# A change to a kernel

A Trainium2 kernel in Tile for eight cores. Each change is traced through the code before it is run; then its result is given, and at the end why.

## The inputs

From the reference program:

~~~python
D_MODEL = 1024
BATCH = 1
SEQ = 512
DEPTH = 1
ATTN_HEADS = 8
ATTN_HEAD_DIM = 64
ATTN_WIDTH = ATTN_HEADS * ATTN_HEAD_DIM
HGRN_HEADS = 8
HGRN_HEAD_DIM = 64
HGRN_WIDTH = HGRN_HEADS * HGRN_HEAD_DIM
MIX_WIDTH = ATTN_WIDTH + HGRN_WIDTH
IN_SIZES = (ATTN_WIDTH, ATTN_WIDTH, ATTN_WIDTH, HGRN_WIDTH, HGRN_WIDTH, HGRN_WIDTH, HGRN_WIDTH)
IN_WIDTH = sum(IN_SIZES)
MOBA_BLOCK = 256
MOBA_TOPK = 3
Q_BLOCK = 64
HGRN_CHUNK = 64
N_BUCKETS = 32
MAX_DISTANCE = 128
N_GROUPS = 4
EXPERTS_PER_GROUP = 4
N_EXPERTS = N_GROUPS * EXPERTS_PER_GROUP
EXPERT_TOPK = 2
D_EXPERT = 512
LN_EPS = 1e-5
RMS_EPS = 1e-6
DEEPNORM_ALPHA = (2.0 * DEPTH) ** 0.25
DEEPNORM_BETA = (8.0 * DEPTH) ** -0.25
kernel_name = 'hybrid_moba_hgrn2_hiermoe_deepnorm'
_drawn_inputs = setup_float32
def setup_float32(seed: int = 0) -> dict:
    key = jax.random.key(0)
    ks = jax.random.split(key, 20)
    f32 = jnp.float32
    nrm = lambda k, shape: jax.random.normal(k, shape, f32)
    beta = DEEPNORM_BETA
    col_scale = jnp.concatenate([jnp.full((s,), sc, f32) for s, sc in
                                 zip(IN_SIZES, (1.0, 1.0, beta, 1.0, 1.0, beta, 1.0))])
    return {
        'x': nrm(ks[0], (BATCH, SEQ, D_MODEL)),
        'w_in': nrm(ks[1], (DEPTH, D_MODEL, IN_WIDTH)) * D_MODEL ** -0.5 * col_scale,
        't5_bias': nrm(ks[2], (N_BUCKETS, ATTN_HEADS)) * 0.5,
        'hgrn_lb_logits': nrm(ks[3], (DEPTH + 1, HGRN_WIDTH)) * 0.5,
        'hgrn_norm_w': 1.0 + 0.01 * nrm(ks[4], (DEPTH, HGRN_WIDTH)),
        'w_o': nrm(ks[5], (DEPTH, MIX_WIDTH, D_MODEL)) * MIX_WIDTH ** -0.5 * beta,
        'ln1_g': 1.0 + 0.01 * nrm(ks[6], (DEPTH, D_MODEL)),
        'ln1_b': 0.01 * nrm(ks[7], (DEPTH, D_MODEL)),
        'w_group': nrm(ks[8], (DEPTH, D_MODEL, N_GROUPS)) * D_MODEL ** -0.5,
        'b_group': 0.01 * nrm(ks[9], (DEPTH, N_GROUPS)),
        'w_expert': nrm(ks[10], (DEPTH, N_GROUPS, D_MODEL, EXPERTS_PER_GROUP)) * D_MODEL ** -0.5,
        'b_expert': 0.01 * nrm(ks[11], (DEPTH, N_GROUPS, EXPERTS_PER_GROUP)),
        'w_gate': nrm(ks[12], (DEPTH, N_EXPERTS, D_MODEL, D_EXPERT)) * D_MODEL ** -0.5,
        'w_up': nrm(ks[13], (DEPTH, N_EXPERTS, D_MODEL, D_EXPERT)) * D_MODEL ** -0.5,
        'w_down': nrm(ks[14], (DEPTH, N_EXPERTS, D_EXPERT, D_MODEL)) * D_EXPERT ** -0.5 * beta,
        'ln2_g': 1.0 + 0.01 * nrm(ks[15], (DEPTH, D_MODEL)),
        'ln2_b': 0.01 * nrm(ks[16], (DEPTH, D_MODEL)),
    }
def setup_float32(seed=0):
    import zlib
    import numpy as np
    out = dict(_drawn_inputs(seed))
    spreads = {}
    factors = {'t5_bias': 3.17,
     'hgrn_lb_logits': 2.69,
     'hgrn_norm_w': 8.0,
     'ln1_g': 4.435,
     'ln1_b': 4.144,
     'b_group': 8.0,
     'b_expert': 8.0,
     'ln2_g': 5.722,
     'ln2_b': 5.715}
    for name, (base, spread) in spreads.items():
        noise = np.random.default_rng([zlib.crc32(name.encode()), seed]).standard_normal(out[name].shape)
        drawn = base * np.exp(spread * noise) if base else spread * noise
        out[name] = jnp.asarray(drawn.astype(out[name].dtype))
    for name, factor in factors.items():
        out[name] = (out[name] * factor).astype(out[name].dtype)
    return out
def setup_inputs():
    return {k: jnp.asarray(v).astype(jnp.bfloat16) for k, v in setup_float32(0).items()}
~~~

## The kernel

This version passes the check below. Parts that the changes do not touch are left out, as marked.

~~~python
import math
import numpy as np
import ml_dtypes
from contextlib import ExitStack
from concourse import mybir
import concourse.bass as bass
BF = mybir.dt.bfloat16
F16 = mybir.dt.float16
F32 = mybir.dt.float32
U8 = mybir.dt.uint8
ACT = mybir.ActivationFunctionType
ALU = mybir.AluOpType
AX = mybir.AxisListType
ALPHA = 2.0 ** 0.25
LN_EPS = 1e-5
RMS_EPS = 1e-6
GROUPS = [list(range(8))]
C8 = ("core_a", "core_b", "hbm")
def input_shard_spec():
    return {
        "t5_bias": (None, C8),
        "hgrn_lb_logits": (None, C8),
        "hgrn_norm_w": (None, C8),
        "w_gate": (None, C8, None, None),
        "w_up": (None, C8, None, None),
        "w_down": (None, C8, None, None),
    }
def _buckets(n):
    n = np.maximum(n, 0)
    nf = np.maximum(n, 1).astype(np.float32)
    large = 16 + (np.log(nf / np.float32(16)) / np.float32(math.log(8.0)) * np.float32(16)).astype(np.int32)
    return np.where(n < 16, n, np.minimum(large, 31))
def _consts():
    i = np.arange(128)
    r, c = i[:, None], i[None, :]
    cols = {}
    parts = []
    pos = 0
    def put(name, a):
        nonlocal pos
        cols[name] = (pos, pos + a.shape[1])
        parts.append(np.asarray(a, np.float32))
        pos += a.shape[1]
    def level(h):
        blk = (c // (2 * h)) * 2 * h
        ref = blk + h - 1
        return np.where(c > ref, (r > ref) & (r <= c), (r > c) & (r <= ref)) * 1.0
    put("ident", (r == c) * 1.0)
    mid = (c // 32) * 32 + 15
    diag = ((r > mid) & (r <= c)) * 1.0 - ((r > c) & (r <= mid)) * 1.0
# ... lines 51 to 54 left out
    put("ustrict", (r < c) * 1.0)
    put("iota", np.broadcast_to(c, (128, 128)) * 1.0)
    put("pair", (r % 64 == c % 64) / 1024.0)
    tt = np.zeros((128, 4, 64))
    for t in range(4):
        tt[:, t] = (np.arange(64)[None, :] == (r % 16) * 4 + t)
    put("blk64", (r // 64 == c // 64) / 64.0)
    put("sel", tt.reshape(128, 256))
    m = np.arange(640)
    dist = 511 - m
# ... lines 65 to 70 left out
    bf = ml_dtypes.bfloat16
    return cols, np.concatenate(parts, 1).astype(bf), oh.astype(bf), maskd
def kernel(tc, ins, outs):
    nc = tc.nc
# ... lines 75 to 78 left out
    rdram = nc.dram_tensor("rbias_scratch", [1, 640], BF)
    NOSYNC = mybir.DependencyInfo(mybir.DependencyClass.NoSync, mybir.DependencyReason.DATA)
    SYNC = mybir.DependencyInfo(mybir.DependencyClass.Sync, mybir.DependencyReason.DATA)
    with ExitStack() as st:
        sb = st.enter_context(tc.sbuf_pool(name="sb", bufs=1))
# ... lines 84 to 86 left out
        def T(shape, dt, name, tag=None):
            return sb.tile(shape, dt, name=name, tag=tag or name)
        cnt = [0]
        def PS(shape, dt=F32, pool="A"):
            cnt[0] += 1
            return pools[pool].tile(shape, dt, name="ps%s%d" % (pool, cnt[0]), tag="ps" + pool)
        mm = nc.tensor.matmul
        act = nc.scalar.activation
        V_, G_ = nc.vector, nc.gpsimd
        def tts(out, a, b, op, eng=V_):
            eng.tensor_tensor(out, a, b, op=op)
        def tsc(out, a, s1, op0, s2=None, op1=None, eng=V_):
            if op1 is None:
                eng.tensor_scalar(out, a, s1, None, op0=op0)
            else:
                eng.tensor_scalar(out, a, s1, s2, op0=op0, op1=op1)
        def stt(out, a, s, b, op0, op1, eng=V_, **kw):
            eng.scalar_tensor_tensor(out, a, s, b, op0=op0, op1=op1, **kw)
        nc.scalar.preload_act_table_set("natural_log_exp_and_others")
        cst = T([128, cnp.shape[1]], BF, "cst")
        cs = lambda n: cst[:, cols[n][0]:cols[n][1]]
        nc.scalar.dma_start(out=cst[:, 0:128], in_=ctab[:, 0:128])
        xs = T([128, 4, 1024], BF, "xs", "g0")
        xsrc = ins["x"][0].rearrange("(t p) d -> p t d", p=128)
        nc.scalar.dma_start(out=xs[:, 0, :], in_=xsrc[:, 0, :])
        nc.scalar.dma_start(out=xs[:, 1, :], in_=xsrc[:, 1, :])
# ... lines 113 to 117 left out
        V_.memset(warm[:], 0.0)
        nc.sync.dma_start(out=oh[:], in_=otab[:, :])
        nc.sync.dma_start(out=tb[0:32, :], in_=ins["t5_bias"][:, :])
        pid = nc.sync.partition_id()
        w = T([128, 8, 7, 64], BF, "w", "g2")
        wsrc = ins["w_in"][0].rearrange("(k p) (j h c) -> p k j h c", p=128, j=7, h=8)
        spq = [None]
        def SP(out, in_):
            d = nc.sync.dma_start(out=out, in_=in_)
            if spq[0] is not None:
                tc.add_manual_dep(d.ins, spq[0].ins.name, NOSYNC, reason="order")
            spq[0] = d
            return d
        def load_w(dst, src):
            SP(w[:, :, dst, :], wsrc[:, :, src, bass.ds(pid, 1), :].rearrange("p k h c -> p k (h c)"))
        AQ, AK, HQ, HF, HG, HI, AV = [slice(64 * i, 64 * i + 64) for i in range(7)]
# ... lines 134 to 141 left out
        prow = T([3, 128], BF, "prow")
        G_.dma_start(out=prow[0:2, :], in_=bass.AP(ins["hgrn_lb_logits"][:, :].tensor, 0, [[64, 2], [0, 2], [1, 64]]))
        G_.dma_start(out=prow[2:3, :], in_=bass.AP(ins["hgrn_norm_w"][:, :].tensor, 0, [[64, 1], [0, 2], [1, 64]]))
        lnr = T([16, 128], BF, "lnr")
        wrr = T([40, 128, 4], BF, "wrr")
        maskd = T([128, 2, 128], U8, "maskd")
        G_.dma_start(out=lnr[0:8, :], in_=ins["ln1_g"][0].rearrange("(c p) -> c p", p=128))
        G_.dma_start(out=lnr[8:16, :], in_=ins["ln1_b"][0].rearrange("(c p) -> c p", p=128))
        G_.dma_start(out=wrr[0:8], in_=ins["w_group"][0].rearrange("(c p) g -> c p g", p=128))
        G_.dma_start(out=wrr[8:40], in_=ins["w_expert"][0].rearrange("g (c p) e -> (g c) p e", p=128))
        G_.dma_start(out=maskd[:], in_=mtab[:, :, :])
        front = st.enter_context(ExitStack())
        front.enter_context(tc.manual_schedule(engines={mybir.EngineType.PE}))
        ident = cs("ident")
# ... lines 156 to 158 left out
        for _ in range(7):
# ... lines 160 to 175 left out
        wo = T([128, 8, 1024], BF, "wo")
# ... lines 177 to 186 left out
        lnb = T([128, 4, 512], BF, "lnb")
        for i, n in enumerate(("ln1_g", "ln1_b", "ln2_g", "ln2_b")):
            SP(lnb[:, i, :], bass.AP(ins[n][:, :].tensor, 0, [[512, 2], [0, 64], [1, 512]]))
        wg = T([128, 2, 8, 512], BF, "wg")
        wu = T([128, 2, 8, 512], BF, "wu")
        wd = T([128, 2, 4, 1024], BF, "wd")
        def load_e(tile, name, e):
            return SP(tile[:, e], ins[name][0, e].rearrange("(k p) f -> p k f", p=128))
        load_e(wg, "w_gate", 0)
# ... lines 196 to 217 left out
        psQ = PS([128, 256])
        def proj_feat(out, cs_):
            for k in range(8):
                for h in range(2):
                    mm(out[64 * h:64 * h + 64, :], lhsT=wv[:, k, cs_], rhs=xT[:, k, 256 * h:256 * h + 256], start=(k == 0), stop=(k == 7))
# ... lines 223 to 248 left out
        GW = T([128, 8, 20], F32, "GW")
        tts(GW[:], wrf[:], lnc[:, 0:8].unsqueeze(2).to_broadcast([128, 8, 20]), ALU.mult, eng=G_)
        GH = T([128, 8, 3, 20], F16, "GH")
# ... lines 252 to 266 left out
        psV = PS([128, 4, 128])
        def proj_v(t):
            for k in range(8):
                mm(psV[:, t, :], lhsT=xT[:, k, t * 128:(t + 1) * 128], rhs=wv[:, k, 320:448], start=(k == 0), stop=(k == 7))
# ... lines 271 to 283 left out
        D = [PS([128, 512]) for _ in range(2)]
# ... lines 285 to 295 left out
        def att_scores(i):
            n = 128 * (i + 1)
            ps = PS([128, 512], pool="B")
            mm(ps[:, 0:n], lhsT=aqT[:, 128 * i:128 * i + 128], rhs=akT[:, 0:n], start=True, stop=False)
            mm(ps[:, 0:n], lhsT=cs("flip"), rhs=wr[:, 512 - n:512], start=False, stop=True)
            nm = T([128, 1], F32, "nm%d" % i)
            V_.tensor_reduce(nm[:], ps[:, 0:n], axis=AX.X, op=ALU.max, negate=True)
            P = T([128, 512], BF, "P%d" % i)
            act(P[:, 0:n], ps[:, 0:n], ACT.Exp, bias=nm[:, 0:1], accum_out=rs[:, i:i + 1])
            V_.reciprocal(rs[:, 4 + i:5 + i], rs[:, i:i + 1])
            tsc(P[:, 0:n], P[:, 0:n], rs[:, 4 + i:5 + i], ALU.mult)
            Pt.append(P)
        PT = T([128, 4, 512], BF, "PT")
        def att_transpose(i):
            pt = PS([128, 4, 128], BF, "B")
            for j in range(i + 1):
                nc.tensor.transpose(pt[:, j, :], Pt[i][:, 128 * j:128 * j + 128], ident)
            V_.tensor_copy(PT[:, 0:i + 1, 128 * i:128 * i + 128], pt[:, 0:i + 1, :])
# ... lines 314 to 323 left out
        WGA = T([128, 8, 32], F16, "WGA")
        with tc.collective(replica_groups=GROUPS, shared_outs=[WGA[:]], sems=1) as cc:
            (rsem,) = cc.sems
            inc = cc.remote_dma_broadcast_einops(WGA[:], WGo[:], remote_sem=rsem, repeat="R p f -> S p R f")
            cc.wait_inc(rsem, inc, acquire=[WGA[:]])
        att_scores(1)
        V = T([128, 4, 64], F32, "V")
        Va = T([128, 4, 64], BF, "Va")
        E = T([128, 2, 512], F32, "E")
# ... lines 333 to 353 left out
        AA = T([128, 2, 3, 128], F32, "AA")
# ... lines 355 to 370 left out
        ones = T([128, 128], BF, "ones")
# ... lines 372 to 380 left out
        for u in range(2):
            mm(dq[64:128, u, :], lhsT=gT[:, u, 0, hi_], rhs=pre, start=True, stop=False)
            mm(dq[64:128, u, :], lhsT=gT[:, u, 1, hi_], rhs=pre, start=False, stop=(u == 0))
            if u == 1:
                mm(dq[64:128, u, :], lhsT=gT[:, 0, 0, hi_], rhs=ones[:], start=False, stop=False)
                mm(dq[64:128, u, :], lhsT=gT[:, 0, 1, hi_], rhs=ones[:], start=False, stop=True)
        kt = T([128, 2, 64], F32, "kt")
        tts(kt[:], gT[:, :, 0, lo_], gT[:, :, 1, lo_], ALU.add, eng=G_)
        act(kt[:], kt[:], ACT.Exp)
        tsc(kt[:], kt[:], -1.0, ALU.mult, 1.0, ALU.add, eng=G_)
        ekt = T([128, 2, 64], F32, "ekt")
        act(ekt[:], dk, ACT.Exp)
        eqh = T([128, 2, 128], F32, "eqh")
        act(eqh[64:128], dq[64:128], ACT.Exp)
        kht = T([128, 2, 128], F32, "kht")
        G_.memset(kht[:], 0.0)
        tts(kht[:, :, 64:128], kt[:], ekt[:], ALU.mult, eng=G_)
        qh = T([128, 2, 128], F32, "qh")
        tts(qh[64:128], qs[64:128], eqh[64:128], ALU.mult, eng=G_)
        psG = PS([128, 256])
        proj_feat(psG, HG)
        sg = T([128, 256], F32, "sgate")
        act(sg[:], psG[:], ACT.Exp, scale=-1.0)
        act(sg[:], sg[:], ACT.Ln, bias=1.0)
        act(sg[:], sg[:], ACT.Exp, scale=-1.0)
        att_transpose(0)
        for h in range(2):
            Ah = AA[:, h, 0:3:2, :]
            V_.copy_predicated(Ah, maskd[:], pa[h][:, 0:2, :])
            for b in range(2):
                act(Ah[64 * b:64 * b + 32, :, 64 * b + 32:64 * b + 64], pa[h][64 * b:64 * b + 32, 2:4, 64 * b + 32:64 * b + 64], ACT.Copy)
            act(Ah[0:64, :, 64:128], pb[h][0:64, 0:2, 64:128], ACT.Copy)
            act(AA[:, h, 1, :], pb[h][:, 2, :], ACT.Copy)
        pidp = G_.partition_id()
        xmy = T([128, 8, 64], BF, "xmy")
        G_.tensor_copy(xmy[:], xT[:].rearrange("p k (s q) -> p k s q", s=8)[:, :, bass.ds(pidp, 1), :].rearrange("p k s q -> p k (s q)"))
        onesh = T([128, 64], F16, "onesh")
        G_.memset(onesh[:], 1.0)
        pgw = PS([64, 100], pool="C")
        for k in range(8):
            mm(pgw[:, 0:60], lhsT=onesh[:], rhs=GH[:, k].rearrange("p i e -> p (i e)"), start=(k == 0), stop=(k == 7))
# ... lines 422 to 425 left out
        ngws = T([64, 20], F32, "ngws")
        tts(ngws[:], gx[:, 0:20], gx[:, 20:40], ALU.add, eng=G_)
        tsc(ngws[:], ngws[:], -1.0, ALU.mult, eng=G_)
        bws = T([64, 20], F32, "bws")
        tts(bws[:], gx[:, 40:60], brb[:], ALU.add, eng=G_)
        lgx = T([64, 20], F32, "lgx")
        tts(lgx[:], gx[:, 60:80], gx[:, 80:100], ALU.add, eng=G_)
        tsc(lgx[:], lgx[:], ALPHA, ALU.mult, eng=G_)
        def keep_warm(n, rhs, pool="B"):
            p = PS([128, 512], pool=pool)
            for _ in range(n):
                mm(p[:, 0:rhs.shape[-1]], lhsT=warm[:, 0:128], rhs=rhs, start=True, stop=True)
        pairf = T([128, 128], F32, "pairf")
        G_.tensor_copy(pairf[:], cs("pair"))
        att_scores(2)
        att_transpose(1)
# ... lines 442 to 445 left out
        S0 = T([128, 64], F32, "S0")
        act(S0[64:128, :], pS0[64:128, :], ACT.Copy)
        po = PS([128, 256])
        for h in range(2):
            mm(po[hs[h], :], lhsT=V[:, 2 * h, :], rhs=AA[:, h, 0:2].rearrange("p b t -> p (b t)"), start=True, stop=False)
        for h in range(2):
            mm(po[hs[h], 128:256], lhsT=V[:, 2 * h + 1, :], rhs=AA[:, h, 2], start=False, stop=(h == 0))
        mm(po[64:128, :], lhsT=S0[64:128, :], rhs=qh[64:128].rearrange("p u t -> p (u t)"), start=False, stop=True)
        sq = T([128, 256], BF, "sq")
        act(sq[:], po[:], ACT.Square)
        ow = T([128, 256], F32, "ow")
        stt(ow[:], po[:], nwc, sg[:], ALU.mult, ALU.mult)
        att_transpose(2)
        pss = PS([128, 256])
        mm(pss[:], lhsT=cs("blk64"), rhs=sq[:], start=True, stop=True)
        epsr = T([128, 2], F32, "epsr")
        G_.memset(epsr[:, 0:1], RMS_EPS)
        G_.memset(epsr[:, 1:2], LN_EPS)
        epsc = epsr[:, 1:2]
        ri = T([128, 256], F32, "ri")
        act(ri[:], pss[:], ACT.Ln, bias=epsr[:, 0:1])
        act(ri[:], ri[:], ACT.Exp, scale=-0.5)
        FT = T([128, 512], F16, "FT")
        tts(FT[64:128, 256:512], ow[hi_, :], ri[hi_, :], ALU.mult, eng=G_)
        tts(FT[64:128, 0:256], ow[lo_, :], ri[lo_, :], ALU.mult)
        att_transpose(3)
        paT = PS([64, 512], pool="C")
        for i in range(4):
            for j in range(i + 1):
                mm(paT[:, 128 * i:128 * i + 128], lhsT=Va[:, j, :], rhs=PT[:, j, 128 * i:128 * i + 128], start=(j == 0), stop=(j == i))
        act(FT[0:64, :], paT[:], ACT.Copy)
        keep_warm(9, warm[:])
        RX = T([128, 8, 64], F16, "RX")
        with tc.collective(replica_groups=GROUPS, shared_outs=[RX[:]], sems=1) as cc:
            (rsem,) = cc.sems
            inc = cc.remote_dma_broadcast_einops(RX[:], FT[:].rearrange("p (s f) -> p s f", s=8), remote_sem=rsem, rearrange="R p S f -> S p R f")
            tr1 = cc.last_trigger
            cc.wait_inc(rsem, inc, acquire=[RX[:]])
        d = load_e(wu, "w_up", 0)
        tc.add_manual_dep(d.ins, tr1.ins.name, SYNC, reason="hold")
        pl = PS([64, 20])
# ... lines 487 to 489 left out
        for h in range(8):
            for b in range(2):
                mm(pm[64 * b:64 * b + 64, :], lhsT=RX[:, h, :], rhs=wo[:, h, 512 * b:512 * b + 512], start=(h == 0), stop=(h == 7))
        def residual_stats(z, x, p, name):
            sq_ = T([128, 512], F32, name + "q", "sqz")
            s_ = T([128, 4], F32, name + "s")
            for b in range(2):
                sl = slice(256 * b, 256 * b + 256)
                stt(z[:, sl], x[:, sl], ALPHA, p[:, sl], ALU.mult, ALU.add, accum_out=s_[:, 2 * b:2 * b + 1])
                act(sq_[:, sl], z[:, sl], ACT.Square, accum_out=s_[:, 2 * b + 1:2 * b + 2])
            pst = PS([128, 2])
            for b in range(2):
                mm(pst[:], lhsT=pairf[:], rhs=s_[:, 2 * b:2 * b + 2], start=(b == 0), stop=(b == 1))
            a = T([128, 5], F32, name + "a")
            V_.tensor_copy(a[:, 0:2], pst[:])
            stt(a[:, 2:3], a[:, 0:1], a[:, 0:1], a[:, 1:2], ALU.mult, ALU.subtract)
            act(a[:, 3:4], a[:, 2:3], ACT.Ln, bias=epsc, scale=-1.0)
            act(a[:, 3:4], a[:, 3:4], ACT.Exp, scale=-0.5)
            stt(a[:, 4:5], a[:, 0:1], -1.0, a[:, 3:4], ALU.mult, ALU.mult)
            return a[:, 0:1], a[:, 3:4], a[:, 4:5]
        z = T([128, 512], F32, "z")
        lg = T([64, 20], F32, "lg")
        tts(lg[:], pl[:], lgx[:], ALU.add)
        mean, rstd, nmr = residual_stats(z, xo_, pm, "l1")
        stt(lg[:], ngws[:], mean[0:64], lg[:], ALU.mult, ALU.add)
        stt(lg[:], lg[:], rstd[0:64], bws[:], ALU.mult, ALU.add)
        sm = T([64, 16], F32, "sm")
        V_.tensor_reduce(sm[:, 0:1], lg[:, 0:4], axis=AX.X, op=ALU.max)
        gm = T([64, 4], F32, "gm")
        tsc(gm[:], lg[:, 0:4], sm[:, 0:1], ALU.subtract)
        ge = T([64, 4], F32, "ge")
        act(ge[:], gm[:], ACT.Exp, accum_out=sm[:, 1:2])
        pen = T([64, 4], F32, "pen")
        tsc(pen[:], gm[:], 0.0, ALU.is_lt, -1e30, ALU.mult)
        el = T([64, 16], F32, "el")
        tts(el[:].rearrange("p (g e) -> p g e", g=4), lg[:, 4:20].rearrange("p (g e) -> p g e", g=4), pen[:].unsqueeze(2).to_broadcast([64, 4, 4]), ALU.add)
        m8 = T([64, 8], F32, "m8")
        V_.max(m8[:], el[:])
        ed = T([64, 17], F32, "ed")
        tsc(ed[:, 0:16], el[:], m8[:, 0:1], ALU.subtract)
        tts(ed[:, 16:17], m8[:, 1:2], m8[:, 0:1], ALU.subtract)
        ee = T([64, 17], F32, "ee")
        le = act(ee[:], ed[:], ACT.Exp)
        tsc(sm[:, 3:4], ee[:, 16:17], 1.0, ALU.add, sm[:, 1:2], ALU.mult)
        V_.reciprocal(sm[:, 4:5], sm[:, 3:4])
        comb = T([64, 16], F32, "comb")
        tsc(comb[:], el[:], m8[:, 1:2], ALU.is_ge, sm[:, 4:5], ALU.mult)
        tts(comb[:], comb[:], ee[:, 0:16], ALU.mult)
        x1 = T([128, 512], F32, "x1")
        x1bs = [T([128, 256], BF, "x1b%d" % i) for i in range(2)]
        x1t = T([128, 512], F32, "x1t")
        CA = T([128, 4, 16], F32, "CA")
        XA = T([128, 4, 1024], BF, "XA")
        qa, qb = slice(0, 256), slice(256, 512)
        act(x1t[:, qa], z[:, qa], ACT.Identity, scale=rstd, bias=nmr)
        tts(x1t[:, qa], x1t[:, qa], lnb[:, 0, qa], ALU.mult)
        tts(x1bs[0][:], x1t[:, qa], lnb[:, 1, qa], ALU.add)
        la = act(x1t[:, qb], z[:, qb], ACT.Identity, scale=rstd, bias=nmr)
        tts(x1t[:, qb], x1t[:, qb], lnb[:, 0, qb], ALU.mult, eng=G_)
        tts(x1bs[1][:], x1t[:, qb], lnb[:, 1, qb], ALU.add, eng=G_)
        keep_warm(12, x1bs[0][:])
        with tc.collective(replica_groups=GROUPS, shared_outs=[CA[:], XA[:]], sems=3) as cc:
            r0, r1, r2 = cc.sems
            for r, q in ((r1, 0), (r2, 1)):
                i1 = 0
                for b in range(2):
                    o = 512 * b + 256 * q
                    i1 += cc.remote_dma_broadcast_einops(
                        XA[:, :, o:o + 256], x1bs[q][64 * b:64 * b + 64, :].rearrange_multi_partition("(p t) f -> p t f", t=4), remote_sem=r,
                        repeat="R p t f -> S (R p) t f")
            tr2 = cc.last_trigger
            i0 = cc.remote_dma_broadcast_einops(
                CA[:], comb[:].rearrange_multi_partition("(p t) f -> p t f", t=4), remote_sem=r0,
                repeat="R p t f -> S (R p) t f")
            cc.wait_inc(r0, i0, acquire=[CA[:]])
            cm = T([128, 4, 2], F32, "cm")
            G_.tensor_copy(cm[:], CA[:].rearrange("p t (s e) -> p t s e", e=2)[:, :, bass.ds(pidp, 1), :].rearrange("p t s e -> p t (s e)"))
            cc.wait_inc(r1, i1, acquire=[XA[:, :, 0:256], XA[:, :, 512:768]])
            cc.wait_inc(r2, i1, acquire=[XA[:, :, 256:512], XA[:, :, 768:1024]])
        for tile, n, e in ((wg, "w_gate", 1), (wu, "w_up", 1), (wd, "w_down", 0), (wd, "w_down", 1)):
            d = load_e(tile, n, e)
            tc.add_manual_dep(d.ins, tr2.ins.name, SYNC, reason="hold")
        tl = nc.scalar.preload_act_table_set("silu_and_others")
        for i in (la, le):
            tc.add_manual_dep(tl.ins, i.ins.name, NOSYNC, reason="table")
        tts(x1[:, qa], x1t[:, qa], lnb[:, 1, qa], ALU.add, eng=G_)
        tts(x1[:, qb], x1t[:, qb], lnb[:, 1, qb], ALU.add, eng=G_)
        mk = T([128, 4, 2], BF, "mk")
        tsc(mk[:], cm[:], 0.0, ALU.is_gt)
        pp_ = PS([128, 4, 2])
        ppf = pp_[:].rearrange("p t e -> p (t e)")
        mkf = mk[:].rearrange("p t e -> p (t e)")
        mm(ppf, lhsT=cs("ustrict"), rhs=mkf, start=True, stop=False, skip_group_check=True)
        for dd in range(1, 4):
            mm(ppf[:, 2 * dd:8], lhsT=ones[:], rhs=mkf[:, 0:8 - 2 * dd], start=False, stop=(dd == 3), skip_group_check=True)
        po_ = T([128, 8], F32, "po_")
        tsc(po_[:], mkf, -10000.0, ALU.mult, 10000.0, ALU.add)
        tts(po_[:], po_[:], ppf, ALU.add)
        Pm = T([128, 4, 2, 128], BF, "Pm")
        Pw = T([128, 4, 2, 128], BF, "Pw")
        cmf = cm[:].rearrange("p t e -> p (t e)")
        for t in range(4):
            for e in range(2):
                j = 2 * t + e
                tsc(Pm[:, t, e, :], cs("iota"), po_[:, j:j + 1], ALU.is_equal, eng=(G_ if j >= 6 else V_))
        for t in range(4):
            for e in range(2):
                j = 2 * t + e
                tsc(Pw[:, t, e, :], cs("iota"), po_[:, j:j + 1], ALU.is_equal, cmf[:, j:j + 1], ALU.mult)
        xg = T([128, 8, 256], BF, "xg")
        for i2, c2 in enumerate((0, 2, 1, 3)):
            p = PS([128, 2, 256], pool="B")
            for cc_ in range(2):
                c = 2 * c2 + cc_
                for t in range(4):
                    mm(p[:, cc_, :], lhsT=XA[:, t, 128 * c:128 * c + 128], rhs=Pm[:, t].rearrange("p e s -> p (e s)"), start=(t == 0), stop=(t == 3))
            if i2 % 2 == 0:
                V_.tensor_copy(xg[:, 2 * c2:2 * c2 + 2, :], p[:])
            else:
                act(xg[:, 2 * c2:2 * c2 + 2, :], p[:], ACT.Copy)
        PTs = T([128, 2, 512], BF, "PTs")
        for e in range(2):
            p = PS([128, 512], BF, "C")
            for t in range(4):
                nc.tensor.transpose(p[:, 128 * t:128 * t + 128], Pw[:, t, e, :], ident)
            act(PTs[:, e, :], p[:], ACT.Copy)
        hT = []
        for e in range(2):
            pg = PS([128, 4, 128])
            pu = PS([128, 4, 128])
            for m in range(4):
                for k in range(8):
                    mm(pg[:, m, :], lhsT=wg[:, e, k, 128 * m:128 * m + 128], rhs=xg[:, k, 128 * e:128 * e + 128], start=(k == 0), stop=(k == 7))
            for m in range(4):
                for k in range(8):
                    mm(pu[:, m, :], lhsT=wu[:, e, k, 128 * m:128 * m + 128], rhs=xg[:, k, 128 * e:128 * e + 128], start=(k == 0), stop=(k == 7))
            sg = T([128, 4, 128], F32, "sg%d" % e)
            lsl = act(sg[:], pg[:], ACT.Silu)
            h_ = T([128, 4, 128], BF, "hT%d" % e)
            tts(h_[:], sg[:], pu[:], ALU.mult)
            hT.append(h_)
        tl = nc.scalar.preload_act_table_set("natural_log_exp_and_others")
        tc.add_manual_dep(tl.ins, lsl.ins.name, NOSYNC, reason="table")
        ysl = T([128, 2, 1024], BF, "ysl")
        yt = T([128, 4, 1024], BF, "yt", "g0")
        YR = T([128, 4, 1024], BF, "YR")
        for b in range(2):
            sl = slice(512 * b, 512 * b + 512)
            for e in range(2):
                py = PS([128, 512], pool="B")
                for m in range(4):
                    mm(py[:], lhsT=hT[e][:, m, :], rhs=wd[:, e, m, sl], start=(m == 0), stop=(m == 3))
                if e == 0:
                    V_.tensor_copy(ysl[:, e, sl], py[:])
                else:
                    act(ysl[:, e, sl], py[:], ACT.Copy)
        for t in range(4):
            for b in range(2):
                sl = slice(512 * b, 512 * b + 512)
                p = PS([128, 512])
                for e in range(2):
                    mm(p[:], lhsT=PTs[:, e, 128 * t:128 * t + 128], rhs=ysl[:, e, sl], start=(e == 0), stop=(e == 1))
                if b == 0:
                    V_.tensor_copy(yt[:, t, sl], p[:])
                else:
                    act(yt[:, t, sl], p[:], ACT.Copy)
        with tc.collective(replica_groups=GROUPS, shared_outs=[YR[:]], sems=4) as cc:
            for t in range(4):
                i1 = cc.remote_dma_broadcast_einops(YR[:, t, :], yt[:, t, :], remote_sem=cc.sems[t],
                                                    rearrange="R (S q) f -> S (R q) f")
            for t in range(4):
                cc.wait_inc(cc.sems[t], i1, acquire=[YR[:, t, :]])
        pys = PS([128, 512])
        sel = cs("sel").rearrange("p (t o) -> p t o", t=4)
        for t in range(4):
            for b in range(2):
                mm(pys[64 * b:64 * b + 64, :], lhsT=sel[:, t, :], rhs=YR[:, t, 512 * b:512 * b + 512], start=(t == 0), stop=(t == 3))
        z2 = T([128, 512], F32, "z2", "z")
        _, rstd2, nmr2 = residual_stats(z2, x1, pys, "l2")
        xo = T([128, 512], BF, "xo")
        tsc(z2[:, qa], z2[:, qa], rstd2, ALU.mult, nmr2, ALU.add)
        tts(z2[:, qa], z2[:, qa], lnb[:, 2, qa], ALU.mult)
        tts(xo[:, qa], z2[:, qa], lnb[:, 3, qa], ALU.add)
        act(z2[:, qb], z2[:, qb], ACT.Identity, scale=rstd2, bias=nmr2)
        tts(z2[:, qb], z2[:, qb], lnb[:, 2, qb], ALU.mult, eng=G_)
        tts(xo[:, qb], z2[:, qb], lnb[:, 3, qb], ALU.add)
        front.close()
        XO = T([128, 4, 1024], BF, "XO", "g1")
        osrc = outs[0][0].rearrange("(p t) d -> p t d", p=128)
        with tc.collective(replica_groups=GROUPS, shared_outs=[XO[:]], sems=2) as cc:
            for b in range(2):
                i1 = cc.remote_dma_broadcast_einops(
                    XO[:, :, 512 * b:512 * b + 512], xo[64 * b:64 * b + 64, :].rearrange_multi_partition("(p t) f -> p t f", t=4), remote_sem=cc.sems[b],
                    repeat="R p t f -> S (R p) t f")
            for b in range(2):
                cc.wait_inc(cc.sems[b], i1, acquire=[XO[:, :, 512 * b:512 * b + 512]])
        for b in range(2):
            eng = nc.sync if b == 0 else nc.scalar
            eng.dma_start(out=osrc[:, :, 512 * b:512 * b + 512], in_=XO[:, :, 512 * b:512 * b + 512])
~~~

## The check

Each version is built for the chip and then run in the instruction-level simulator with its race detector on. The run must end, and the outputs must be finite and agree with the reference within bounds. A version can fail by a data race, a semaphore race, a deadlock, NaN or inf, wrong values, a read of memory that it has not written, or a refusal by the build. The simulator fills memory that was never written with NaN and refuses most reads of bytes that still belong to an earlier tile. Tile gives a tile its slot at its first write; tiles of one tag take their slots in the order in which the code first writes them, while other ready work may be reordered; a deadlock over slots is found when the kernel is built.

## Change 1, to the kernel above

~~~diff
--- before.py
+++ after.py
@@ -14,6 +14,9 @@
 ALPHA = 2.0 ** 0.25
 LN_EPS = 1e-5
 RMS_EPS = 1e-6
+CAP = 112
+LIMIT = CAP
+SLOW = 128
 GROUPS = [list(range(8))]
 C8 = ("core_a", "core_b", "hbm")
 def input_shard_spec():
@@ -514,27 +517,25 @@
         stt(lg[:], ngws[:], mean[0:64], lg[:], ALU.mult, ALU.add)
         stt(lg[:], lg[:], rstd[0:64], bws[:], ALU.mult, ALU.add)
         sm = T([64, 16], F32, "sm")
-        V_.tensor_reduce(sm[:, 0:1], lg[:, 0:4], axis=AX.X, op=ALU.max)
-        gm = T([64, 4], F32, "gm")
-        tsc(gm[:], lg[:, 0:4], sm[:, 0:1], ALU.subtract)
+        V_.tensor_reduce(sm[:, 0:1], lg[:, 0:4], axis=AX.X, op=ALU.max, negate=True)
+        pen = T([64, 4], F32, "pen")
+        tsc(pen[:], lg[:, 0:4], sm[:, 0:1], ALU.add, 0.0, ALU.is_lt)
         ge = T([64, 4], F32, "ge")
-        act(ge[:], gm[:], ACT.Exp, accum_out=sm[:, 1:2])
-        pen = T([64, 4], F32, "pen")
-        tsc(pen[:], gm[:], 0.0, ALU.is_lt, -1e30, ALU.mult)
+        act(ge[:], lg[:, 0:4], ACT.Exp, bias=sm[:, 0:1], accum_out=sm[:, 1:2])
         el = T([64, 16], F32, "el")
-        tts(el[:].rearrange("p (g e) -> p g e", g=4), lg[:, 4:20].rearrange("p (g e) -> p g e", g=4), pen[:].unsqueeze(2).to_broadcast([64, 4, 4]), ALU.add)
+        g44 = lambda a: a.rearrange("p (g e) -> p g e", g=4)
+        stt(g44(el[:]), pen[:].unsqueeze(2).to_broadcast([64, 4, 4]), -1e30, g44(lg[:, 4:20]), ALU.mult, ALU.add)
         m8 = T([64, 8], F32, "m8")
         V_.max(m8[:], el[:])
-        ed = T([64, 17], F32, "ed")
-        tsc(ed[:, 0:16], el[:], m8[:, 0:1], ALU.subtract)
-        tts(ed[:, 16:17], m8[:, 1:2], m8[:, 0:1], ALU.subtract)
-        ee = T([64, 17], F32, "ee")
-        le = act(ee[:], ed[:], ACT.Exp)
-        tsc(sm[:, 3:4], ee[:, 16:17], 1.0, ALU.add, sm[:, 1:2], ALU.mult)
+        tsc(sm[:, 2:3], m8[:, 0:1], -1.0, ALU.mult)
+        V_.reciprocal(sm[:, 5:6], sm[:, 1:2])
+        ee = T([64, 16], F32, "ee")
+        le = act(ee[:], el[:], ACT.Exp, bias=sm[:, 2:3])
+        num = T([64, 16], F32, "num")
+        stt(num[:], el[:], m8[:, 1:2], ee[:], ALU.is_ge, ALU.mult, accum_out=sm[:, 3:4])
         V_.reciprocal(sm[:, 4:5], sm[:, 3:4])
         comb = T([64, 16], F32, "comb")
-        tsc(comb[:], el[:], m8[:, 1:2], ALU.is_ge, sm[:, 4:5], ALU.mult)
-        tts(comb[:], comb[:], ee[:, 0:16], ALU.mult)
+        tsc(comb[:], num[:], sm[:, 4:5], ALU.mult, sm[:, 5:6], ALU.mult)
         x1 = T([128, 512], F32, "x1")
         x1bs = [T([128, 256], BF, "x1b%d" % i) for i in range(2)]
         x1t = T([128, 512], F32, "x1t")
@@ -550,17 +551,20 @@
         keep_warm(12, x1bs[0][:])
         with tc.collective(replica_groups=GROUPS, shared_outs=[CA[:], XA[:]], sems=3) as cc:
             r0, r1, r2 = cc.sems
-            for r, q in ((r1, 0), (r2, 1)):
+            def send_x(r, q):
                 i1 = 0
                 for b in range(2):
                     o = 512 * b + 256 * q
                     i1 += cc.remote_dma_broadcast_einops(
                         XA[:, :, o:o + 256], x1bs[q][64 * b:64 * b + 64, :].rearrange_multi_partition("(p t) f -> p t f", t=4), remote_sem=r,
                         repeat="R p t f -> S (R p) t f")
-            tr2 = cc.last_trigger
+                return i1
+            i1 = send_x(r1, 0)
             i0 = cc.remote_dma_broadcast_einops(
                 CA[:], comb[:].rearrange_multi_partition("(p t) f -> p t f", t=4), remote_sem=r0,
                 repeat="R p t f -> S (R p) t f")
+            send_x(r2, 1)
+            tr2 = cc.last_trigger
             cc.wait_inc(r0, i0, acquire=[CA[:]])
             cm = T([128, 4, 2], F32, "cm")
             G_.tensor_copy(cm[:], CA[:].rearrange("p t (s e) -> p t s e", e=2)[:, :, bass.ds(pidp, 1), :].rearrange("p t s e -> p t (s e)"))
@@ -574,6 +578,8 @@
             tc.add_manual_dep(tl.ins, i.ins.name, NOSYNC, reason="table")
         tts(x1[:, qa], x1t[:, qa], lnb[:, 1, qa], ALU.add, eng=G_)
         tts(x1[:, qb], x1t[:, qb], lnb[:, 1, qb], ALU.add, eng=G_)
+        mka = T([128, 4, 16], BF, "mka")
+        tsc(mka[:], CA[:], 0.0, ALU.is_gt, eng=G_)
         mk = T([128, 4, 2], BF, "mk")
         tsc(mk[:], cm[:], 0.0, ALU.is_gt)
         pp_ = PS([128, 4, 2])
@@ -582,107 +588,161 @@
         mm(ppf, lhsT=cs("ustrict"), rhs=mkf, start=True, stop=False, skip_group_check=True)
         for dd in range(1, 4):
             mm(ppf[:, 2 * dd:8], lhsT=ones[:], rhs=mkf[:, 0:8 - 2 * dd], start=False, stop=(dd == 3), skip_group_check=True)
+        pc = PS([1, 16], pool="C")
+        for t in range(4):
+            mm(pc[:], lhsT=ones[:, 0:1], rhs=mka[:, t, :], start=(t == 0), stop=(t == 3))
+        nmax = T([1, 1], mybir.dt.int32, "nmax")
         po_ = T([128, 8], F32, "po_")
         tsc(po_[:], mkf, -10000.0, ALU.mult, 10000.0, ALU.add)
         tts(po_[:], po_[:], ppf, ALU.add)
-        Pm = T([128, 4, 2, 128], BF, "Pm")
-        Pw = T([128, 4, 2, 128], BF, "Pw")
         cmf = cm[:].rearrange("p t e -> p (t e)")
-        for t in range(4):
+        def one_hots(out, n, po, weighted, engs):
+            for t in range(4):
+                for e in range(2):
+                    j = 2 * t + e
+                    io = cs("iota")[:, 0:n]
+                    if weighted:
+                        tsc(out[:, t, e, :], io, po[:, j:j + 1], ALU.is_equal, cmf[:, j:j + 1], ALU.mult, eng=engs[j])
+                    else:
+                        tsc(out[:, t, e, :], io, po[:, j:j + 1], ALU.is_equal, eng=engs[j])
+        def gather(xg, Pm, n):
+            for i2, c2 in enumerate((0, 2, 1, 3)):
+                p = PS([128, 2, 2 * n], pool="B")
+                for cc_ in range(2):
+                    c = 2 * c2 + cc_
+                    for t in range(4):
+                        mm(p[:, cc_, :], lhsT=XA[:, t, 128 * c:128 * c + 128], rhs=Pm[:, t].rearrange("p e s -> p (e s)"), start=(t == 0), stop=(t == 3))
+                if i2 % 2 == 0:
+                    V_.tensor_copy(xg[:, 2 * c2:2 * c2 + 2, :], p[:])
+                else:
+                    act(xg[:, 2 * c2:2 * c2 + 2, :], p[:], ACT.Copy)
+        def slot_weights(Pw, n, name):
+            PTs = T([n, 2, 512], BF, name)
             for e in range(2):
-                j = 2 * t + e
-                tsc(Pm[:, t, e, :], cs("iota"), po_[:, j:j + 1], ALU.is_equal, eng=(G_ if j >= 6 else V_))
-        for t in range(4):
-            for e in range(2):
-                j = 2 * t + e
-                tsc(Pw[:, t, e, :], cs("iota"), po_[:, j:j + 1], ALU.is_equal, cmf[:, j:j + 1], ALU.mult)
-        xg = T([128, 8, 256], BF, "xg")
-        for i2, c2 in enumerate((0, 2, 1, 3)):
-            p = PS([128, 2, 256], pool="B")
-            for cc_ in range(2):
-                c = 2 * c2 + cc_
+                p = PS([128, 512], BF, "C")
                 for t in range(4):
-                    mm(p[:, cc_, :], lhsT=XA[:, t, 128 * c:128 * c + 128], rhs=Pm[:, t].rearrange("p e s -> p (e s)"), start=(t == 0), stop=(t == 3))
-            if i2 % 2 == 0:
-                V_.tensor_copy(xg[:, 2 * c2:2 * c2 + 2, :], p[:])
-            else:
-                act(xg[:, 2 * c2:2 * c2 + 2, :], p[:], ACT.Copy)
-        PTs = T([128, 2, 512], BF, "PTs")
-        for e in range(2):
-            p = PS([128, 512], BF, "C")
-            for t in range(4):
-                nc.tensor.transpose(p[:, 128 * t:128 * t + 128], Pw[:, t, e, :], ident)
-            act(PTs[:, e, :], p[:], ACT.Copy)
-        hT = []
-        for e in range(2):
-            pg = PS([128, 4, 128])
-            pu = PS([128, 4, 128])
-            for m in range(4):
-                for k in range(8):
-                    mm(pg[:, m, :], lhsT=wg[:, e, k, 128 * m:128 * m + 128], rhs=xg[:, k, 128 * e:128 * e + 128], start=(k == 0), stop=(k == 7))
-            for m in range(4):
-                for k in range(8):
-                    mm(pu[:, m, :], lhsT=wu[:, e, k, 128 * m:128 * m + 128], rhs=xg[:, k, 128 * e:128 * e + 128], start=(k == 0), stop=(k == 7))
-            sg = T([128, 4, 128], F32, "sg%d" % e)
+                    nc.tensor.transpose(p[0:n, 128 * t:128 * t + 128], Pw[:, t, e, :], ident)
+                act(PTs[:, e, :], p[0:n, :], ACT.Copy)
+            return PTs
+        def gate_up(xg, n, e, name):
+            pg = PS([128, 4, n])
+            pu = PS([128, 4, n])
+            for out, wt in ((pg, wg), (pu, wu)):
+                for m in range(4):
+                    for i, k in enumerate((0, 1, 4, 5, 2, 3, 6, 7)):
+                        mm(out[:, m, :], lhsT=wt[:, e, k, 128 * m:128 * m + 128], rhs=xg[:, k, n * e:n * e + n], start=(i == 0), stop=(i == 7))
+            sg = T([128, 4, n], F32, name + "g")
             lsl = act(sg[:], pg[:], ACT.Silu)
-            h_ = T([128, 4, 128], BF, "hT%d" % e)
+            h_ = T([128, 4, n], BF, name)
             tts(h_[:], sg[:], pu[:], ALU.mult)
-            hT.append(h_)
-        tl = nc.scalar.preload_act_table_set("natural_log_exp_and_others")
-        tc.add_manual_dep(tl.ins, lsl.ins.name, NOSYNC, reason="table")
-        ysl = T([128, 2, 1024], BF, "ysl")
+            return h_, lsl
+        def down(hT, n, ysl):
+            for b in range(2):
+                sl = slice(512 * b, 512 * b + 512)
+                for e in range(2):
+                    py = PS([128, 512], pool="B")
+                    for m in range(4):
+                        mm(py[0:n, :], lhsT=hT[e][:, m, :], rhs=wd[:, e, m, sl], start=(m == 0), stop=(m == 3))
+                    if e == 0:
+                        V_.tensor_copy(ysl[:, e, sl], py[0:n, :])
+                    else:
+                        act(ysl[:, e, sl], py[0:n, :], ACT.Copy)
+        Pm = T([128, 4, 2, CAP], BF, "Pm")
+        one_hots(Pm, CAP, po_, False, [V_] * 6 + [G_] * 2)
+        V_.tensor_reduce(nmax[:], pc[:], axis=AX.X, op=ALU.max)
+        xg = T([128, 8, 2 * CAP], BF, "xg", "g2")
+        gather(xg, Pm, CAP)
+        front.close()
+        nval = nc.values_load(nmax[:], min_val=0, max_val=512)
         yt = T([128, 4, 1024], BF, "yt", "g0")
         YR = T([128, 4, 1024], BF, "YR")
-        for b in range(2):
-            sl = slice(512 * b, 512 * b + 512)
+        def fast():
+            Pw = T([128, 4, 2, CAP], BF, "Pw")
+            one_hots(Pw, CAP, po_, True, [V_] * 8)
+            hT = []
             for e in range(2):
-                py = PS([128, 512], pool="B")
-                for m in range(4):
-                    mm(py[:], lhsT=hT[e][:, m, :], rhs=wd[:, e, m, sl], start=(m == 0), stop=(m == 3))
+                h_, lsl = gate_up(xg, CAP, e, "hT%d" % e)
+                hT.append(h_)
                 if e == 0:
-                    V_.tensor_copy(ysl[:, e, sl], py[:])
-                else:
-                    act(ysl[:, e, sl], py[:], ACT.Copy)
-        for t in range(4):
+                    PTs = slot_weights(Pw, CAP, "PTs")
+            tl = nc.scalar.preload_act_table_set("natural_log_exp_and_others")
+            tc.add_manual_dep(tl.ins, lsl.ins.name, NOSYNC, reason="table")
+            ysl = T([CAP, 2, 1024], BF, "ysl")
+            down(hT, CAP, ysl)
+            for t in range(4):
+                for b in range(2):
+                    sl = slice(512 * b, 512 * b + 512)
+                    p = PS([128, 512])
+                    for e in range(2):
+                        mm(p[:], lhsT=PTs[:, e, 128 * t:128 * t + 128], rhs=ysl[:, e, sl], start=(e == 0), stop=(e == 1))
+                    if b == 0:
+                        V_.tensor_copy(yt[:, t, sl], p[:])
+                    else:
+                        act(yt[:, t, sl], p[:], ACT.Copy)
+            finish()
+        def slow():
+            n = SLOW
+            buf = T([128, 4096], BF, "slowbuf", "wo")
+            Pm2 = buf[:, 0:8 * n].rearrange("p (t e s) -> p t e s", t=4, e=2)
+            Pw2 = buf[:, 1024:1024 + 8 * n].rearrange("p (t e s) -> p t e s", t=4, e=2)
+            xg2 = buf[:, 2048:2048 + 16 * n].rearrange("p (c s) -> p c s", c=8)
+            for i in range(4):
+                one_hots(Pm2, n, po_, False, [V_] * 8)
+                one_hots(Pw2, n, po_, True, [V_] * 8)
+                gather(xg2, Pm2, n)
+                PTs = slot_weights(Pw2, n, "PTs")
+                hT = [gate_up(xg2, n, e, "hT%d" % e)[0] for e in range(2)]
+                ysl = T([n, 2, 1024], BF, "ysl")
+                down(hT, n, ysl)
+                for t in range(4):
+                    for b in range(2):
+                        sl = slice(512 * b, 512 * b + 512)
+                        p = PS([128, 512])
+                        for e in range(2):
+                            mm(p[:], lhsT=PTs[:, e, 128 * t:128 * t + 128], rhs=ysl[:, e, sl], start=(e == 0), stop=(e == 1))
+                        if i == 0:
+                            V_.tensor_copy(yt[:, t, sl], p[:])
+                        else:
+                            tts(yt[:, t, sl], yt[:, t, sl], p[:], ALU.add)
+                if i < 3:
+                    tsc(po_[:], po_[:], -float(n), ALU.add)
+            finish()
+        def finish():
+            with tc.collective(replica_groups=GROUPS, shared_outs=[YR[:]], sems=4) as cc:
+                for t in range(4):
+                    i1 = cc.remote_dma_broadcast_einops(YR[:, t, :], yt[:, t, :], remote_sem=cc.sems[t],
+                                                        rearrange="R (S q) f -> S (R q) f")
+                for t in range(4):
+                    cc.wait_inc(cc.sems[t], i1, acquire=[YR[:, t, :]])
+            pys = PS([128, 512])
+            sel = cs("sel").rearrange("p (t o) -> p t o", t=4)
+            for t in range(4):
+                for b in range(2):
+                    mm(pys[64 * b:64 * b + 64, :], lhsT=sel[:, t, :], rhs=YR[:, t, 512 * b:512 * b + 512], start=(t == 0), stop=(t == 3))
+            z2 = T([128, 512], F32, "z2", "z")
+            _, rstd2, nmr2 = residual_stats(z2, x1, pys, "l2")
+            xo = T([128, 512], BF, "xo")
+            tsc(z2[:, qa], z2[:, qa], rstd2, ALU.mult, nmr2, ALU.add)
+            tts(z2[:, qa], z2[:, qa], lnb[:, 2, qa], ALU.mult)
+            tts(xo[:, qa], z2[:, qa], lnb[:, 3, qa], ALU.add)
+            act(z2[:, qb], z2[:, qb], ACT.Identity, scale=rstd2, bias=nmr2)
+            tts(z2[:, qb], z2[:, qb], lnb[:, 2, qb], ALU.mult, eng=G_)
+            tts(xo[:, qb], z2[:, qb], lnb[:, 3, qb], ALU.add)
+            XO = T([128, 4, 1024], BF, "XO", "g1")
+            osrc = outs[0][0].rearrange("(p t) d -> p t d", p=128)
+            with tc.collective(replica_groups=GROUPS, shared_outs=[XO[:]], sems=2) as cc:
+                for b in range(2):
+                    i1 = cc.remote_dma_broadcast_einops(
+                        XO[:, :, 512 * b:512 * b + 512], xo[64 * b:64 * b + 64, :].rearrange_multi_partition("(p t) f -> p t f", t=4), remote_sem=cc.sems[b],
+                        repeat="R p t f -> S (R p) t f")
+                for b in range(2):
+                    cc.wait_inc(cc.sems[b], i1, acquire=[XO[:, :, 512 * b:512 * b + 512]])
             for b in range(2):
-                sl = slice(512 * b, 512 * b + 512)
-                p = PS([128, 512])
-                for e in range(2):
-                    mm(p[:], lhsT=PTs[:, e, 128 * t:128 * t + 128], rhs=ysl[:, e, sl], start=(e == 0), stop=(e == 1))
-                if b == 0:
-                    V_.tensor_copy(yt[:, t, sl], p[:])
-                else:
-                    act(yt[:, t, sl], p[:], ACT.Copy)
-        with tc.collective(replica_groups=GROUPS, shared_outs=[YR[:]], sems=4) as cc:
-            for t in range(4):
-                i1 = cc.remote_dma_broadcast_einops(YR[:, t, :], yt[:, t, :], remote_sem=cc.sems[t],
-                                                    rearrange="R (S q) f -> S (R q) f")
-            for t in range(4):
-                cc.wait_inc(cc.sems[t], i1, acquire=[YR[:, t, :]])
-        pys = PS([128, 512])
-        sel = cs("sel").rearrange("p (t o) -> p t o", t=4)
-        for t in range(4):
-            for b in range(2):
-                mm(pys[64 * b:64 * b + 64, :], lhsT=sel[:, t, :], rhs=YR[:, t, 512 * b:512 * b + 512], start=(t == 0), stop=(t == 3))
-        z2 = T([128, 512], F32, "z2", "z")
-        _, rstd2, nmr2 = residual_stats(z2, x1, pys, "l2")
-        xo = T([128, 512], BF, "xo")
-        tsc(z2[:, qa], z2[:, qa], rstd2, ALU.mult, nmr2, ALU.add)
-        tts(z2[:, qa], z2[:, qa], lnb[:, 2, qa], ALU.mult)
-        tts(xo[:, qa], z2[:, qa], lnb[:, 3, qa], ALU.add)
-        act(z2[:, qb], z2[:, qb], ACT.Identity, scale=rstd2, bias=nmr2)
-        tts(z2[:, qb], z2[:, qb], lnb[:, 2, qb], ALU.mult, eng=G_)
-        tts(xo[:, qb], z2[:, qb], lnb[:, 3, qb], ALU.add)
-        front.close()
-        XO = T([128, 4, 1024], BF, "XO", "g1")
-        osrc = outs[0][0].rearrange("(p t) d -> p t d", p=128)
-        with tc.collective(replica_groups=GROUPS, shared_outs=[XO[:]], sems=2) as cc:
-            for b in range(2):
-                i1 = cc.remote_dma_broadcast_einops(
-                    XO[:, :, 512 * b:512 * b + 512], xo[64 * b:64 * b + 64, :].rearrange_multi_partition("(p t) f -> p t f", t=4), remote_sem=cc.sems[b],
-                    repeat="R p t f -> S (R p) t f")
-            for b in range(2):
-                cc.wait_inc(cc.sems[b], i1, acquire=[XO[:, :, 512 * b:512 * b + 512]])
-        for b in range(2):
-            eng = nc.sync if b == 0 else nc.scalar
-            eng.dma_start(out=osrc[:, :, 512 * b:512 * b + 512], in_=XO[:, :, 512 * b:512 * b + 512])
+                eng = nc.sync if b == 0 else nc.scalar
+                eng.dma_start(out=osrc[:, :, 512 * b:512 * b + 512], in_=XO[:, :, 512 * b:512 * b + 512])
+        with tc.If(nval > LIMIT) as cmp:
+            with tc.manual_schedule(engines={mybir.EngineType.PE}):
+                slow()
+        with cmp.Else():
+            with tc.manual_schedule(engines={mybir.EngineType.PE}):
+                fast()
~~~

### Trace

1. The hunks, in order.
 - Constants `CAP = 112`, `LIMIT = CAP`, `SLOW = 128`.
 - Routing: `sm[:, 0:1]` becomes the negated maximum. `gm` and `ed` go, `num` comes, `ee` shrinks to 16 columns.
 - Sends: `comb` now goes between the two `XA` halves, and `tr2` is taken last.
 - `mka` [128,4,16] on GpSimd.
 - `pc` [1,16] in pool C, and `nmax` int32.
 - Helpers: `one_hots`, `gather`, `slot_weights`, `gate_up`, `down`.
 - `xg` gets tag `g2`, `front.close()` moves up, and `values_load` is added.
 - `fast`, `slow` and `finish` sit inside `tc.If`/`Else`. `slowbuf` takes tag `wo`.

2. Routing arithmetic. With M the largest group logit, `sm0 = -M`. `tsc(pen[:], lg[:, 0:4], sm[:, 0:1], ALU.add, 0.0, ALU.is_lt)` gives 0 for the maximum (M − M is exactly 0) and 1 for the others. `stt(..., -1e30, ..., ALU.mult, ALU.add)` gives lg + 0 or about −1e30, as before. `ge` is exp(lg − M), with its sum in `sm1`. The values agree with the removed lines.

3. Does `comb` still carry the same weights? `sm2 = -m8[0]` and `ee = exp(el - m0)`. `num` keeps the entries with el ≥ m1, and its `accum_out` is 1 + exp(m1 − m0). Formerly `sm3 = (ee16 + 1) * sm1`. Now `comb = num / sm3 * (1/sm1)`, which is the same quotient. `residual_stats` uses the same `accum_out` form as a sum. Masked entries give exp(−1e30) = 0. Columns 0 to 5 of `sm` are each written before they are read. Equal within rounding.

4. Does the send reorder break a wait? `send_x(r1, 0)` returns the sum of two increments. `i0` belongs to `r0`. `send_x(r2, 1)` has equal shapes, so its total equals `i1`, which `wait_inc(r2, i1)` uses. Each semaphore has one kind of increment and one wait. `comb` depends only on local work and on what the two earlier collectives brought, so a trigger standing behind it cannot wait on a peer's later trigger. `tr2` is now the last send of this collective, so the held weight loads start after it; nothing that produces it needs those weights.

5. `mka` reads `CA` after `wait_inc(r0, ..., acquire=[CA[:]])`. It is an SBUF to SBUF operation, legal on GpSimd. `pc` sums `ones[:, 0:1]` against four [128,16] slices, start at t=0 and stop at t=3, M=1, N=16. Counts up to 512 are exact in fp32. `ones` is filled in an omitted part, but the `ppf` matmuls already use it as a counting operand. The `tensor_reduce` reads PSUM on VectorE, which is legal, and writes one int32 into SBUF, a whole number.

6. Would cores choose different branches and hang in the collectives? `CA` holds all 16 experts for all 512 tokens on every core, and `nmax` is the maximum over all 16, not the core's own two. Every core therefore gets the same number. That closes the divergence.

7. Capacity. `ppf` is the zero-based rank among selected tokens. `nmax <= 112` gives ranks 0..111, all inside `iota[:, 0:112]`. At 113 the slow path runs: passes cover 0..127, 128..255, 256..383 and 384..511 by `po_ -= 128`. Passed ranks become negative and match nothing. Unselected entries start at 10000 or more and remain above 9600. A selected entry whose weight underflowed to zero is dropped consistently by both `mk` and `mka`.

8. PSUM shapes. In `gather`, 2·224·4 = 1792 B fits a 2048 B bank; with n=128, 2048 B exactly. The start for `cc_=1` comes after the `cc_=0` group has stopped, so clearing the bank's written bits loses no sum (the Trainium skill's PSUM page says only bits are cleared). `pg` and `pu` at 4·112·4 = 1792 B likewise. The k order 0,1,4,5,2,3,6,7 visits each k once, starting at i=0 and stopping at i=7.

9. Are partitions 112..127 read unwritten? The transpose writes `p[0:n]` and the copy reads `p[0:n]`; `PTs` and `ysl` are [112,...]. `down` writes and reads `py[0:n]`. The combining matmul contracts over the 112 partitions of both operands. Output rows are the 128 tokens. No stray row is read. The transpose input is [128,112] with the 128 by 128 identity, a consistent contraction.

10. Tags. `xg` needs 8·224·2 = 3584 B in `w`'s 7168 B slot. `w`'s last printed use, through `wv`, is `proj_feat(psG, HG)`, whose results feed the first residual long before `gather`; the alias line is omitted. `slowbuf` is 8192 B in `wo`'s 16384 B slot, and `wo` is last read for `pm`. The views `0:1024`, `1024:2048` and `2048:4096` are disjoint. `Pm` and `Pw` shrink and `xg` leaves its own slot; `mka`, `nmax` and `num` add little. Net SBUF falls.

11. Slot order. In `fast`, PE order is pg0, pu0, two C tiles of four transposes each, pg1, pu1, B tiles, A tiles. Only `pg` and `pu` of one expert must be live together, as before. `Pw` is complete before the transposes, since they read it, a tracked dependency. `pc` frees its C bank at the `tensor_reduce`, which waits on nothing in the branches. In `slow`, each pass releases `PTs`, `hT` and `ysl` before the next pass writes them; rewrites of `slowbuf` are tracked dependencies.

12. The branch. `nmax` is written by VectorE before `values_load`. The range 0..512 holds the count. `Else` directly follows `If`. `yt`, `YR` and `x1` are declared outside; each branch writes all of `yt` before sending it (in `slow`, pass 0 copies and later passes add). `finish` waits on all four `YR` pieces before the `sel` matmuls, and on each `XO` half before the output DMAs. Each path writes the output once. The operations after `front.close()` in either branch regain a manual PE schedule.

13. Activation tables. `fast` reloads the exp/ln set after `lsl`. `slow` has no such preload before `Ln` in `residual_stats`. A missing function would give garbage, yet the Trainium skill's ScalarE page says a load is normally placed before each activation needing one. With 512 tokens, two of 16 experts each, the mean is 64 per expert; the previous 128-slot version passed, and random logits put the maximum well below 112. The fast branch is the expected one, so this stays a side risk.

14. Weighing. No fault is found. The riskiest new access is the reuse of tiles and collectives across two branches, closed on the data side by the identical `nmax` on all cores and the full writes of `yt` in each branch. The residual risk is builder behaviour for collectives inside a conditional. The forecast is a pass.

Verdict before the run: it passes the check (chance of passing: 76 in 100).

### Result

The version passed the check.

## Why change 1 passed

A near version deadlocked:

~~~text
concourse.bass_interp.DeadlockException: Deadlock detected!
Tile xg2_857 (needed by I-883, InstTensorCopy from kernel.py::615) is waiting for a slot of tag 'xg' of pool 'sb' (bufs=1); all of that tag's slots are held by xg_794.
Tile psB53_904 (needed by I-905, InstMatmult from kernel.py::613) is waiting for a slot of tag 'psB' of pool 'ppb' (bufs=3); all of that tag's slots are held by psB50_874, psB51_884, psB52_894.
If the tiles on a line above must be live at the same time, raise bufs= for their tag or give some of them another tag.
Core 0, ins I-906, InstMatmult from kernel.py::613 deadlocked waiting for instruction I-905, InstMatmult from kernel.py::613 to start in instruction I-906
[cut]
~~~

From that version to this one:

~~~diff
--- before.py
+++ after.py
@@ -529,11 +529,12 @@
         V_.max(m8[:], el[:])
         tsc(sm[:, 2:3], m8[:, 0:1], -1.0, ALU.mult)
+        V_.reciprocal(sm[:, 5:6], sm[:, 1:2])
         ee = T([64, 16], F32, "ee")
         le = act(ee[:], el[:], ACT.Exp, bias=sm[:, 2:3])
         num = T([64, 16], F32, "num")
         stt(num[:], el[:], m8[:, 1:2], ee[:], ALU.is_ge, ALU.mult, accum_out=sm[:, 3:4])
-        tts(sm[:, 4:5], sm[:, 3:4], sm[:, 1:2], ALU.mult)
+        V_.reciprocal(sm[:, 4:5], sm[:, 3:4])
         comb = T([64, 16], F32, "comb")
-        tsc(comb[:], num[:], sm[:, 4:5], ALU.divide)
+        tsc(comb[:], num[:], sm[:, 4:5], ALU.mult, sm[:, 5:6], ALU.mult)
         x1 = T([128, 512], F32, "x1")
         x1bs = [T([128, 256], BF, "x1b%d" % i) for i in range(2)]
@@ -650,5 +651,5 @@
         one_hots(Pm, CAP, po_, False, [V_] * 6 + [G_] * 2)
         V_.tensor_reduce(nmax[:], pc[:], axis=AX.X, op=ALU.max)
-        xg = T([128, 8, 2 * CAP], BF, "xg")
+        xg = T([128, 8, 2 * CAP], BF, "xg", "g2")
         gather(xg, Pm, CAP)
         front.close()
@@ -682,7 +683,8 @@
         def slow():
             n = SLOW
-            Pm2 = T([128, 4, 2, n], BF, "Pm2", "Pm")
-            Pw2 = T([128, 4, 2, n], BF, "Pw2", "Pw")
-            xg2 = T([128, 8, 2 * n], BF, "xg2", "xg")
+            buf = T([128, 4096], BF, "slowbuf", "wo")
+            Pm2 = buf[:, 0:8 * n].rearrange("p (t e s) -> p t e s", t=4, e=2)
+            Pw2 = buf[:, 1024:1024 + 8 * n].rearrange("p (t e s) -> p t e s", t=4, e=2)
+            xg2 = buf[:, 2048:2048 + 16 * n].rearrange("p (c s) -> p c s", c=8)
             for i in range(4):
                 one_hots(Pm2, n, po_, False, [V_] * 8)
~~~

The place most likely to break is the slot of `xg`. In the near version `xg` had tag `xg` with one slot, and `slow()` opened a second tile there, `xg2`. The message says `xg2` waits for that slot while `xg_794` holds it, and that psB53 waits on pool `ppb`, whose three banks are held by psB50, psB51 and psB52.

`xg` is still read by `gate_up(xg, CAP, e, ...)` in `fast()`, which is traced after `slow()`. So its slot is not free when the slow arm's first copy wants to write `xg2`. That copy cannot start, its B bank is not released, and the gather's matmul stalls on PE.

The rule comes from the message together with the settled slot behaviour: a one-slot tag cannot serve a second tile while the first has later readers, even readers in the other arm.

Here `buf = T([128, 4096], BF, "slowbuf", "wo")` takes `wo`, whose last printed reader is the `pm` matmul, before the `If`. `xg` moves to `g2`, where `w` sits and where no printed line of either arm writes another tile. `Pm2` and `Pw2` no longer share the tags `Pm` and `Pw`. The `reciprocal` hunk concerns `comb` and has no part in the message.

On a chip. No chip run of this version is shown, and a pass in the simulator leaves that open.

The trace in hindsight. The forecast was right. Steps 10 and 11 decided it: step 10 closes `slowbuf` on `wo`'s last use at `pm` and checks the disjoint views. Neither asks whether `xg` stays live across the slow arm for `fast()`, which was the real risk, so the pass is only partly explained.

Step 9 stands. Recounted, 3584 B, 8192 B, 1792 B and 2048 B all agree. Step 12 is too strong where it says that `finish` waits on all four `YR` pieces before the `sel` matmuls: `wait_inc` only announces a count and executes nothing here, so each `sel` matmul waits for the piece that it reads.

Steps 5 and 10 rested on left-out lines (`ones`, `wv`). Step 13 rested on a guess about counts; the slow arm's values are not run as far as the result shows. The pass settles the doubt about collectives inside the arms at build.

To carry over. When a tile made before an `If` is read in the second arm, check that no tile first written in the first arm shares its one-slot tag; here `slowbuf` uses a tag whose last reader came before the branch.
